# A change to a kernel

A Trainium2 kernel in raw Bass. Each change is traced through the code before it is run; then its result is given, and at the end why.

## The inputs

From the reference program:

~~~python
D_MODEL = 1024
BATCH = 1
SEQ = 512
DEPTH = 2
N_A_LAYERS = DEPTH // 2
N_B_LAYERS = DEPTH - N_A_LAYERS
A_HEADS = 8
A_HEAD_DIM = D_MODEL // A_HEADS
MOBA_BLOCK = 256
MOBA_TOPK = 3
MOBA_Q_CHUNK = 64
B_HEADS = 8
QK_NOPE_DIM = 128
QK_ROPE_DIM = 64
V_HEAD_DIM = D_MODEL // B_HEADS
Q_LORA_RANK = D_MODEL // 2
KV_LORA_RANK = D_MODEL // 4
MLA_Q_BLOCK = 128
D_FF = ((8 * D_MODEL // 3 + 255) // 256) * 256
ROPE_THETA = 10000.0
NORM_EPS = 1e-6
N_SUBLAYER_NORMS = 6
kernel_name = "yoco_moba_mla_macaron_sandwich"
_drawn_inputs = setup_inputs
def setup_inputs(seed: int = 0) -> dict:
    key = jax.random.key(seed)
    ks = jax.random.split(key, 20)
    def w(k, shape, fan_in):
        return jax.random.normal(k, shape, jnp.float32) * fan_in ** -0.5
    def gain(k, shape):
        return 1.0 + 0.02 * jax.random.normal(k, shape, jnp.float32)
    return {
        'x': jax.random.normal(ks[0], (BATCH, SEQ, D_MODEL), jnp.float32),
        'norm_gains': gain(ks[1], (DEPTH, N_SUBLAYER_NORMS, D_MODEL)),
        'ffn_w1': w(ks[2], (DEPTH, 2, D_MODEL, D_FF), D_MODEL),
        'ffn_w3': w(ks[3], (DEPTH, 2, D_MODEL, D_FF), D_MODEL),
        'ffn_w2': w(ks[4], (DEPTH, 2, D_FF, D_MODEL), D_FF),
        'moba_w_qkv': w(ks[5], (N_A_LAYERS, D_MODEL, 3 * A_HEADS * A_HEAD_DIM), D_MODEL),
        'moba_w_o': w(ks[6], (N_A_LAYERS, A_HEADS * A_HEAD_DIM, D_MODEL), A_HEADS * A_HEAD_DIM),
        'mla_w_dq': w(ks[7], (N_B_LAYERS, D_MODEL, Q_LORA_RANK), D_MODEL),
        'mla_q_norm': gain(ks[8], (N_B_LAYERS, Q_LORA_RANK)),
        'mla_w_uq': w(ks[9], (N_B_LAYERS, Q_LORA_RANK, B_HEADS * (QK_NOPE_DIM + QK_ROPE_DIM)), Q_LORA_RANK),
        'mla_w_o': w(ks[10], (N_B_LAYERS, B_HEADS * V_HEAD_DIM, D_MODEL), B_HEADS * V_HEAD_DIM),
        'kv_in_norm': gain(ks[11], (D_MODEL,)),
        'w_dkv_kr': w(ks[12], (D_MODEL, KV_LORA_RANK + QK_ROPE_DIM), D_MODEL),
        'kv_norm': gain(ks[13], (KV_LORA_RANK,)),
        'w_ukv': w(ks[14], (KV_LORA_RANK, B_HEADS * (QK_NOPE_DIM + V_HEAD_DIM)), KV_LORA_RANK),
    }
def setup_inputs(seed=0):
    import zlib
    import numpy as np
    out = dict(_drawn_inputs(seed))
    spreads = {}
    factors = {'mla_q_norm': 8.0, 'kv_in_norm': 5.434, 'kv_norm': 5.03}
    for name, (base, spread) in spreads.items():
        noise = np.random.default_rng([zlib.crc32(name.encode()), seed]).standard_normal(out[name].shape)
        drawn = base * np.exp(spread * noise) if base else spread * noise
        out[name] = jnp.asarray(drawn.astype(out[name].dtype))
    for name, factor in factors.items():
        out[name] = (out[name] * factor).astype(out[name].dtype)
    return out
~~~

## The kernel

This version passes the check below. Parts that the changes do not touch are left out, as marked.

~~~python
from contextlib import ExitStack
import concourse.bass as bass
from concourse import mybir
ALU = mybir.AluOpType
ACT = mybir.ActivationFunctionType
F32 = mybir.dt.float32
F32R = mybir.dt.float32r
AX_X = mybir.AxisListType.X
P = 128
SLOTS = 4
UT = 8
NEG = -3.0e38
def yoco_kernel(nc: bass.Bass, x, norm_gains, ffn_w1, ffn_w3, ffn_w2, moba_w_qkv, moba_w_o, mla_w_dq,
                mla_q_norm, mla_w_uq, mla_w_o, kv_in_norm, w_dkv_kr, kv_norm, w_ukv,
                rope_a, rope_r, out):
    _, S, D = x.shape
    L, _, _, FF = ffn_w1.shape
    KD = D // P
    KF = FF // P
    TS = S // P
    HEADS = moba_w_o.shape[1] // P
    QR = mla_w_dq.shape[2]
    KQ = QR // P
    KVR = kv_norm.shape[0]
    KK = KVR // P
    ROPE = w_dkv_kr.shape[1] - KVR
    HQ = P + ROPE
# ... lines 28 to 31 left out
    DOWN = [min(UT, KF - s) for s in range(0, KF, UT)]
    ND = len(DOWN)
    assert KD == UT and KF == 22 and ND == 3 and TS == 4 and HEADS == 8 and ROPE == 64 and KQ == 4 and KK == 2
    FS, KH = 6, KD // 2
    FAST = KF - FS
# ... lines 37 to 43 stand in the diff
    TAIL_FFN, TAIL_WO = (KD - 2, KD - 1), (KD - 4, KD - 3, KD - 2, KD - 1)
    VM = KQ + 2 * TS
    MLA_R = VM + 5 * (HEADS // 2)
# ... lines 47 to 50 left out
    U0 = [sum(len(s) for s in stages[:i]) for i in range(len(stages))]
    R0 = [sum(results[:i]) for i in range(len(stages))]
# ... lines 53 to 59 left out
    for st in FFN_STAGE:
# ... lines 61 to 67 left out
    (N_PRE0, N_F0, N_PRE1, N_MOBA, N_PRE2, N_F1, N_PRE3, N_CKV, N_F2, N_PRE4, N_CQ, N_MLA, N_PRE5, N_F3) = range(14)
# ... lines 69 to 87 left out
    SQ_SCALE = [D ** -0.5] * 14
# ... lines 89 to 100 left out
    with ExitStack() as ctx:
# ... lines 102 to 117 left out
        raw = sb("raw", [P, SLOTS, UT, P])
# ... lines 119 to 192 left out
        acc = [ctx.enter_context(nc.psum_tensor(f"acc{i}", [P, S], F32)) for i in range(4)]
# ... lines 194 to 204 left out
        V_UNITS, V_RES = 2 * KD // 2, 2 * TS
        def tail_banks(n, e):
            if n in POST_FFN:
                return ((acc[2], acc[3]), (sco[1], sco[2]))[e]
# ... lines 209 to 219 stand in the diff
        wo_bank = (acc[0], acc[1], sco[1], sco[2])
        def sem(name):
            return ctx.enter_context(nc.semaphore(name))
        raw_full = [sem(f"raw_full{i}") for i in range(SLOTS)]
# ... lines 224 to 226 left out
        first_lo = sem("first_lo")
# ... lines 228 to 231 left out
        w_lo = sem("w_lo")
        unit_done = sem("unit_done")
        head_psum = sem("head_psum")
        half_psum = sem("half_psum")
        evacuated = sem("evacuated")
# ... lines 237 to 279 left out
        latent_psum = sem("latent_psum")
# ... lines 281 to 292 left out
        cq_hi = sem("cq_hi")
        cq_lo = sem("cq_lo")
# ... lines 295 to 304 left out
        def piece_parts(b):
            parts, o = [], 0
# ... lines 307 to 326 left out
        def latent_part(i, a):
            g, c = divmod(i, TS)
            return oM[a][:, KH * g:KH * (g + 1), c * P:(c + 1) * P]
        def o_of(n, a):
            return oT[:, a, n] if n < HEADS else oM[a][:, n - HEADS]
        def query_key(n):
            return (qk_next[:, 0], qk_next[:, 1]) if n > HEADS and n % 2 else (qh[:], kh[:])
# ... lines 334 to 346 stand in the diff
                return {"k": (head_psum, 1), "q": (unit_done, mla_unit(0, 0) + 1)}[a]
            return {"q": (head_psum, h + 1), "k": (unit_done, mla_unit(h // 2, h) + 1)}[a]
        @block.sync
        def _(sp):
            def slot_free(u):
                if isinstance(u, int) and u < SLOTS:
                    return
                sp.wait_ge(w_lo, u - SLOTS + 1)
            def load(slot, j, src):
                n, w = src.shape[1], src.shape[2]
                sp.dma_start(raw[:, slot, j:j + n, 0:w], src).then_inc(raw_full[slot], 16)
            def rope_columns(even, odd):
                return ((0, even), (ROPE, odd))
            def kpn(w):
                return w.rearrange("(k p) n -> p k n", p=P)
            def ffn(st, layer, i):
# ... lines 363 to 368 left out
                if st == 0:
                    load_x(0)
                    for a, w in enumerate((w1, w3)):
                        sp.dma_start(raw[:, a, 0:KH], w[:, 0:KH, 0:P]).then_inc(first_in[a], 16)
# ... lines 373 to 404 left out
            def shared_kv():
                dkv = kpn(w_dkv_kr)
                plain(KV_U0, dkv, range(0, KVR, P))
                for part in range(2):
                    u = KV_U0 + KK + part
                    slot_free(u)
                    sp.dma_start(raw[:, u % SLOTS, 0:UT // 2, 0:ROPE],
                                 dkv[:, part * UT // 2:(part + 1) * UT // 2, KVR:KVR + ROPE]
                                 ).then_inc(raw_full[u % SLOTS], 16)
            def load_x(e):
                for c in range(HT * e, HT * (e + 1)):
                    sp.dma_start(xin[:, c], x[0, c * P:(c + 1) * P]).then_inc(x_in[c], 16)
            ffn(0, 0, 0)
            qkv = kpn(moba_w_qkv[0])
            for i in range(V_UNITS):
                g, j = divmod(i, KD // 2)
                slot_free(U0[1] + i)
                sp.dma_start(raw[:, i % SLOTS].rearrange("p (k h) n -> p k (h n)", k=2),
                             qkv[:, 2 * j:2 * j + 2, (2 * HEADS + VG * g) * P:(2 * HEADS + VG * (g + 1)) * P]
                             ).then_inc(raw_full[i % SLOTS], 16)
            plain(U0[1] + V_UNITS, qkv, [HEADS * P * a + P * h for h in range(HEADS) for a in range(2)])
            plain(U0[1] + 3 * HEADS, kpn(moba_w_o[0]), range(0, D, P))
            ffn(2, 0, 1)
            ffn(4, 1, 0)
# ... lines 429 to 451 stand in the diff
            for q in range(KD // 2):
                sp.wait_ge(copied_act, q + 1)
                sp.dma_start(ov[:, 0, :, 2 * P * q:2 * P * (q + 1)], xout[:, 0, :, 2 * P * q:2 * P * (q + 1)]
                             ).then_inc(stored, 16)
            for i in range(4):
                sp.wait_ge(copied_dve, i + 1)
                c, cols = out_part(i)
                sp.dma_start(ov[:, 1, c, cols], xout[:, 1, c, cols]).then_inc(stored, 16)
            sp.wait_ge(stored, 16 * KD)
# ... lines 461 to 506 left out
        def _(act):
            s = nc.scalar
            COPY, SQUARE, EXP, SILU = ACT.Copy, ACT.Square, ACT.Exp, ACT.Silu
# ... lines 510 to 516 left out
            def split(u):
                if u < NU:
                    split_hi(u % SLOTS, units[u][0], u, landed[u])
# ... lines 520 to 533 left out
            def tail_square(n, u_end, e, i):
# ... lines 535 to 539 left out
                s.activation(last_square(n, i)[:, half(e)], tail_banks(n, e)[i][:, half(e)], SQUARE,
                             scale=SQ_SCALE[n]).then_inc(sq_last, 1)
            def tail_y(n, e, i, g_post):
                y_tile(TAIL[n][i], tail_banks(n, e)[i], g_post, half(e))
            def x_hi(t, e, m, groups, gcol):
                group = [k for k, (a, b) in enumerate(groups) if a <= m < b][0]
                act.wait_ge(x_ready, X0[t] + len(groups) * e + group + 1)
                s.activation(xg[:, 0, m, half(e)], xT[:, m, half(e)], COPY,
                             scale=gains[:, gcol + m:gcol + m + 1]).then_inc(xhi_ready, 1)
            def x_squares(t, n, e):
# ... lines 550 to 552 left out
                for k in range(0, KD, KD // 2):
                    s.activation(sqs[:, k:k + KD // 2, half(e)], xT[:, k:k + KD // 2, half(e)], SQUARE,
                                 scale=SQ_SCALE[n]).then_inc(sq_ready, 1)
# ... lines 556 to 581 left out
            def ffn(st, n_post, g_pre, g_post, kv=None):
# ... lines 583 to 617 left out
                def tile_hi(f, i, slot, count, free):
                    dst, src = wh[:, min(i, 1)], raw[:, slot + min(i, 1)]
# ... lines 620 to 623 left out
                    if i == 2:
                        dst, src = wh[:].rearrange("p s k n -> p (s k) n")[:, 2 * UT:3 * UT + KH], ssum[:]
# ... lines 626 to 722 left out
            def probT_split(n, pieces):
                for b in pieces:
                    act.wait_ge(probT_psum, 3 * n + b + 1)
                    for src, at_ in piece_parts(b):
                        ins = s.activation(probT[:, 0, at_], src, COPY)
                    ins.then_inc(probT_hi, 1)
# ... lines 729 to 758 left out
            for e in range(2):
# ... lines 760 to 765 left out
                for m in range(KD):
# ... lines 767 to 774 left out
                    s.activation(xg[:, 0, m, half(e)], xT[:, m, half(e)], COPY,
                                 scale=gains[:, m:m + 1]).then_inc(xhi_ready, 1)
# ... lines 777 to 787 left out
            def values_hi(i):
# ... lines 789 to 794 left out
                s.activation(values_part(i, 0), att_banks[1][i][:].rearrange("p (h d) -> p h d", d=P), COPY,
                             scale=rtok[:, c:c + 1]).then_inc(v_hi, 1)
            def exchanged(h, i):
                exchange(evacuated, r + V_RES + 2 * h + i + 1, (rope_q, rope_k)[i])
            def rotated(h, i):
                act.wait_ge(roped, 2 * h + i + 1)
                if h:
                    act.wait_ge(score_psum, 3 * h)
                part((qh, kh)[i][:, 0], (rope_q, rope_k)[i][1][:])
# ... lines 804 to 825 left out
            for h in range(HEADS):
                if h:
                    probT_split(h - 1, (0, 1))
                if h + 1 < HEADS:
                    rotated(h + 1, 0)
# ... lines 831 to 847 stand in the diff
                    exchanged(h + 2, 0)
            probT_split(HEADS - 1, (0, 1, 2))
# ... lines 850 to 864 left out
            for w in (KV_U0 + KK, KV_U0 + KK + 1):
                act.wait_ge(raw_full[w % SLOTS], landed[w])
# ... lines 867 to 869 left out
            def kv_results():
                split(KV_U0 + 4)
                split(KV_U0 + 5)
                for i in range(KK):
                    act.wait_ge(evacuated, R0[KV_ST] + SLOTS + i + 1)
                    square(N_CKV, i, ck[:, i])
                act.wait_ge(evacuated, R0[KV_ST] + SLOTS + KK + 1)
                for i, o in ((ROPE, 0), (0, ROPE)):
                    s.activation(T[2][o:o + ROPE], T[1][i:i + ROPE], COPY).then_inc(kr_swapped, 1)
# ... lines 879 to 886 left out
            for i in range(KK):
                s.activation(ckT[:, 0, i], ck[:, i], COPY).then_inc(cq_hi, 1)
            s.activation(key_hi, ck[:, KK], COPY).then_inc(cq_hi, 1)
            def cq_hi_of(m):
                act.wait_ge(unit_done, u + m + 1)
                s.activation(cqT[:, 0, m], acc[m][:], COPY, scale=gains[:, G_Q + m:G_Q + m + 1]
                             ).then_inc(cq_hi, 1)
# ... lines 894 to 901 stand in the diff
            split(u + 5)
            cq_hi_of(1)
# ... lines 904 to 907 left out
            load_table(EXP)
            for i in range(TS):
# ... lines 910 to 918 stand in the diff
            def rotated(gg, i):
                act.wait_ge(roped, 2 * HEADS + 2 + gg)
                part(qrT[ROPE * i:ROPE * (i + 1), i], T[3][ROPE * i:ROPE * (i + 1)])
# ... lines 922 to 924 left out
            def query(h):
                direct("q", h, query_key(HEADS + h)[0][:, 0])
            def key(h):
                direct("k", h, query_key(HEADS + h)[1][:, 0])
# ... lines 929 to 934 stand in the diff
            rotated(0, 1)
            query(1)
            split(u + 11)
            split(u + 12)
            for h in range(HEADS):
                n, g = HEADS + h, h // 2 + 1
                even, odd = h % 2 == 0 and h + 2 < HEADS, h % 2 == 1 and h + 2 < HEADS
# ... lines 942 to 949 left out
                if h == 0:
                    key(1)
                if odd:
                    key(h + 1)
                softmax_exp(n)
# ... lines 955 to 966 stand in the diff
            o_split(2 * HEADS - 1)
            out_proj(u + KQ + 16, N_MLA, gain(1, 3, 0))
            x_update(X_MLA, N_MLA, gain(1, 3, 0), U0[6], gain(1, 4, 0), N_PRE5)
            split(U0[6] + 4)
# ... lines 971 to 983 left out
            for i in range(4):
                act.wait_ge(x_psum, KD + KD // 2 + i + 1)
                c, cols = out_part(i)
                s.activation(xout[:, 1, c, cols], xt_bank[i][:], COPY).then_inc(copied_act, 1)
        @block.vector
        def _(dve):
            v = nc.vector
            def split_lo(slot, tiles, u):
                dve.wait_ge(w_hi, u + 1)
                v.tensor_tensor(wl[:, slot, 0:tiles], raw[:, slot, 0:tiles], f32(wh[:, slot, 0:tiles]),
                                ALU.subtract).then_inc(w_lo, 1)
            def split(u):
                if u < NU:
                    split_lo(u % SLOTS, units[u][0], u)
# ... lines 998 to 1005 left out
            def add_square(n, i):
                dve.wait_ge(sq_ready, SQ0[n] + i + 1)
                dve.wait_ge(sumsq_added, A0[n] + i - 1)
                if i == 1 and n != N_CQ:
                    ins = v.scalar_tensor_tensor(out=sumsq[:], in0=sumsq[:], scalar=EPS / P, in1=square_buf(n, i)[:],
                                                 op0=ALU.add, op1=ALU.add)
                else:
                    ins = v.tensor_tensor(sumsq[:], sumsq[:], square_buf(n, i)[:], ALU.add)
                ins.then_inc(sumsq_added, 1)
# ... lines 1015 to 1102 left out
            def ffn(st, n_post, kv=None):
# ... lines 1104 to 1182 left out
                def tile_lo(w, i, slot):
                    dve.wait_ge(w_hi, w + i + 1)
                    if i == 2:
                        cols = slice(2 * UT, 3 * UT + KH)
                        dst, high = (b[:].rearrange("p s k n -> p (s k) n")[:, cols] for b in (wl, wh))
                        src = ssum[:]
                    else:
                        dst, high, src = wl[:, i], wh[:, i], raw[:, slot + i]
# ... lines 1191 to 1273 left out
            def part(n, dst, src):
                dve.wait_ge(part_hi, n + 1)
                v.tensor_tensor(dst[:, 1], src[:], f32(dst[:, 0]), ALU.subtract).then_inc(part_lo, 1)
# ... lines 1277 to 1281 left out
            def softmax_mask(n):
# ... lines 1283 to 1285 left out
                for c in range(TS):
                    bank, o = BANK[c]
# ... lines 1288 to 1302 stand in the diff
                    v.scalar_tensor_tensor(out=nmx[:], in0=mx[:], scalar=-1.0, in1=qscale[:],
                                           op0=ALU.mult, op1=ALU.mult).then_inc(nmx_ready, 1)
# ... lines 1305 to 1310 left out
            def probT_split(n, pieces):
                for b in pieces:
                    dve.wait_ge(probT_hi, 3 * n + b + 1)
                    for src, at_ in piece_parts(b):
                        ins = v.tensor_tensor(probT[:, 1, at_], src, f32(probT[:, 0, at_]), ALU.subtract)
                    ins.then_inc(probT_lo, 1)
            def o_split(n):
                dve.wait_ge(o_hi, n + 1)
                v.tensor_tensor(o_of(n, 1), aux[:], f32(o_of(n, 0)), ALU.subtract).then_inc(o_lo, 1)
# ... lines 1320 to 1374 left out
            def products(h, i):
                if h:
                    dve.wait_ge(part_lo, 2 * (h - 1) + i + 1)
                rope_products(u + V_UNITS + 2 * h + i + 1, att_banks[1][V_RES + 2 * h + i][:], cosR, sinR,
                              (rope_q, rope_k)[i])
            def rotated(h, i):
                part(2 * h + i, (qh, kh)[i], (rope_q, rope_k)[i][1])
# ... lines 1382 to 1397 left out
            for h in range(HEADS):
# ... lines 1399 to 1402 left out
                if h + 1 < HEADS:
                    rotated(h + 1, 0)
                    if h == 0:
                        rotated(1, 1)
# ... lines 1407 to 1421 stand in the diff
                    o_split(h - 1)
            probT_split(HEADS - 1, (0, 1, 2))
# ... lines 1424 to 1435 left out
            for w in (KV_U0 + KK, KV_U0 + KK + 1):
                dve.wait_ge(w_hi, w + 1)
                v.tensor_tensor(wh[:, w % SLOTS, 0:UT // 2, ROPE:2 * ROPE], raw[:, w % SLOTS, 0:UT // 2, 0:ROPE],
                                f32(wh[:, w % SLOTS, 0:UT // 2, 0:ROPE]), ALU.subtract).then_inc(w_lo, 1)
            def kv_results():
                split(KV_U0 + 4)
                split(KV_U0 + 5)
                for m in range(KK):
                    dve.wait_ge(unit_done, KV_U0 + m + 1)
                    v.tensor_tensor(ck[:, m], sco[1 + m][:], Rb[:], ALU.mult).then_inc(evacuated, 1)
                dve.wait_ge(unit_done, KV_U0 + KK + 2)
                dve.wait_ge(hid_ready, KF * FFN_STAGE[KV_ST] + 2)
                v.tensor_tensor(T[1][:], sco[0][:], Rb[:], ALU.mult).then_inc(evacuated, 1)
# ... lines 1449 to 1470 left out
            for i in range(KK):
                dve.wait_ge(cq_hi, i + 1)
                v.tensor_tensor(ckT[:, 1, i], ck[:, i], f32(ckT[:, 0, i]), ALU.subtract).then_inc(cq_lo, 1)
            dve.wait_ge(cq_hi, KK + 1)
            v.tensor_tensor(key_rest, ck[:, KK], f32(key_hi), ALU.subtract).then_inc(cq_lo, 1)
            dve.wait_ge(cq_lo, KK + 1)
            for i in range(2):
                v.tensor_scalar(key_lo[i], f32(key_rest), row_half[:, i:i + 1], None, ALU.mult).then_inc(cq_lo, 1)
            def cq_lo_of(m):
                dve.wait_ge(cq_hi, KK + 1 + m + 1)
                dve.wait_ge(sq_ready, SQ0[N_CQ] + m + 1)
                v.scalar_tensor_tensor(out=cqT[:, 1, m], in0=acc[m][:], scalar=gains[:, G_Q + m:G_Q + m + 1],
                                       in1=f32(cqT[:, 0, m]), op0=ALU.mult, op1=ALU.subtract
# ... lines 1484 to 1490 stand in the diff
            row_sums(xvar[:], 0).then_inc(r_ready, 1)
            cq_lo_of(0)
# ... lines 1493 to 1497 left out
            cq_lo_of(3)
            for i in range(TS):
# ... lines 1500 to 1508 stand in the diff
                v.tensor_tensor(dst[:, 1], att_banks[5][mla_rr[a, h]][:], f32(dst[:, 0]), ALU.subtract
                                ).then_inc(evacuated, 1)
                parts[0] += 1
            def products(gg):
                rope_products(mla_unit(gg) + 1, att_banks[5][mla_rr["r", gg]][:], cosT, sinT)
            def rotated(i):
                rows, beside = slice(ROPE * i, ROPE * (i + 1)), slice(ROPE * (1 - i), ROPE * (2 - i))
                dve.wait_ge(part_hi, parts[0] + 1)
                v.tensor_tensor(qrT[beside, i], T[3][rows], f32(qrT[rows, i]), ALU.subtract).then_inc(part_lo, 1)
                parts[0] += 1
            def query(h):
# ... lines 1520 to 1536 stand in the diff
                step(row_sums(var[:], 0))
                v.scalar_tensor_tensor(out=var[:], in0=xvar[:], scalar=EPS * QR / KVR, in1=var[:],
                                       op0=ALU.mult, op1=ALU.add).then_inc(var_ready, 1)
            def query_scale():
# ... lines 1541 to 1546 stand in the diff
                if h:
# ... lines 1548 to 1555 stand in the diff
                if odd:
                    rotated(0)
                    rotated(1)
                    key(h + 1)
                if even:
                    products(g)
                softmax_norm(n)
# ... lines 1563 to 1572 stand in the diff
            o_split(2 * HEADS - 1)
            out_proj(u + KQ + 16, N_MLA)
            x_update(X_MLA, N_MLA, gain(1, 4, 0), U0[6], R0[6])
            pre_norm(N_PRE5, U0[6])
# ... lines 1577 to 1594 left out
        def _(pe):
# ... lines 1596 to 1610 left out
            def mean(n, e=0, cols=range(TS), parts=None):
                pe.wait_ge(sumsq_added, A0[n + 1] - (LAST[n] - 1 if LAST[n] and e == 0 else 0))
                if LAST[n]:
                    pe.wait_ge(sq_last, SQ_LAST0[n] + LAST[n] * (e + 1))
                if EV0[n]:
                    pe.wait_ge(r_ready, EV0[n])
                if parts is None:
                    parts = [sumsq[:] if n in (N_CKV, N_CQ) else sqs[:, 0]]
                o = 0
                for c in cols:
                    for src in parts:
                        ins = t.transpose(norm_bank[e][:, o:o + P], src[:, c * P:(c + 1) * P], ident[:])
                        o += P
                ins.then_inc(var_psum, 1)
# ... lines 1625 to 1630 left out
            def post_mean(n, e):
                mean(n, e, range(HT * e, HT * (e + 1)), [sumsq[:], last_square(n, LAST[n] - 1)[:]])
            def post_spread(n, e):
                spread(n, e, range(HT * e, HT * (e + 1)))
            def unit(u, dst, moving, n=UT, **kw):
# ... lines 1636 to 1648 stand in the diff
                            ins.then_inc(unit_done, 1)
                    if after is not None:
# ... lines 1651 to 1657 left out
            def all_values(xg0, n_post, n_pre):
                u, r = U0[1], R0[1]
                pe.wait_ge(evacuated, r - LAST[n_post])
                for e in range(2):
                    for k in range(KD):
                        if e == 0:
                            pe.wait_ge(w_lo, u + k // 2 + 1)
                        pe.wait_ge(xg_ready, xg0 + KD * e + k + 1)
                        for c in range(HT * e, HT * (e + 1)):
# ... lines 1667 to 1676 stand in the diff
                            mean(n_pre)
                for e in range(2):
                    for k in range(KD):
                        w = u + KD // 2 + k // 2
                        pe.wait_ge(w_lo, w + 1)
# ... lines 1682 to 1691 left out
            def quad(st, xg0, n_post, n_pre, between=None):
                u, r = U0[st], R0[st]
# ... lines 1694 to 1700 stand in the diff
                        if not first and (p, k) == (1, 1):
                            mean(n_pre)
                        if not first and (p, k) == (1, 5) and n_pre != N_PRE4:
                            spread(n_pre)
                    return after
                for e in range(2):
                    for p in range(2):
                        if e == 0 and n_post is not None:
                            pe.wait_ge(evacuated, r - (LAST[n_post] if p == 0 else 0))
# ... lines 1710 to 1713 left out
            def shared_kv():
                pair(KV_U0, (sco[1], sco[2]), xkv, XG0[X_F1] + 2 * KD, slice(0, S), True, True)
                pe.wait_ge(r_ready, EV0[N_PRE3])
                for w, k0 in ((KV_U0 + KK, 0), (KV_U0 + KK + 1, UT // 2)):
                    pe.wait_ge(w_lo, w + 1)
# ... lines 1719 to 1724 left out
            def out_rows(q):
                pe.wait_ge(evacuated, R0[6] + results[6] - LAST[N_F3])
# ... lines 1727 to 1829 left out
            def att_dst(st, rr):
                if att_free[st][rr]:
                    pe.wait_ge(evacuated, R0[st] + att_free[st][rr])
                return att_banks[st][rr][:]
            def scores(n, rope=None):
# ... lines 1835 to 1837 left out
                else:
                    pe.wait_ge(evacuated, R0[1] + V_RES)
# ... lines 1840 to 1851 left out
            def prob_transposes(n, pieces):
                pe.wait_ge(prob_ready, TS * (n + 1))
                if n == 0:
                    pe.wait_ge(evacuated, R0[1] + V_RES + TS)
                for b in pieces:
                    if b == 1 and n >= HEADS:
                        key_last = min((n - HEADS + 1) // 2 * 2 + 1, HEADS - 1)
                        pe.wait_ge(evacuated, R0[5] + mla_rr["k", key_last] + 1)
# ... lines 1860 to 1867 left out
            def values(n):
                if n:
                    pe.wait_ge(o_lo, n)
# ... lines 1871 to 1877 stand in the diff
                        pe.wait_ge(probT_lo, 3 * n + j + 1)
                    w = max(TS - j, 2) * P
                    end = TOFF[j] + (TS - j) * P
                    ins = product(aux[:, S - w:S], v_h[:, j], v_l[:, j], probT[:, 0, end - w:end],
                                  probT[:, 1, end - w:end], j == 0, j == TS - 1)
                ins.then_inc(pv_psum, 1)
            def out_proj(st, u, r, n, heads, last_scores):
# ... lines 1885 to 1888 left out
                def heads_done(m, first, end):
                    if first == 0:
                        pe.wait_ge(w_lo, u + m + 1)
# ... lines 1892 to 1895 left out
                first, second = HEADS - 4, 0
# ... lines 1897 to 1899 left out
                else:
                    pe.wait_ge(o_lo, last - 2)
                    first, second = HEADS - 3, 3
# ... lines 1903 to 1925 left out
                for i, m in enumerate(TAIL_WO):
                    if i > 1:
                        pe.wait_ge(evacuated, att + i - 1)
                    if i:
                        pe.wait_ge(w_lo, u + m + 1)
                    else:
                        pe.wait_ge(wo_lo, POST_WO.index(n) + 1)
                    def rest_of_unit(k, i=i, m=m):
                        if (i, k) == (0, KH):
                            pe.wait_ge(w_lo, u + m + 1)
                    tiles(tail_banks(n, 0)[i][:, half(0)], (u + m) % SLOTS, 0, UT, heads_out(half(0)),
# ... lines 1937 to 1945 stand in the diff
            pe.wait_ge(const_ready, 3)
            def x_transposes(e):
                for c in range(HT * e, HT * (e + 1)):
                    pe.wait_ge(x_in[c], 16)
                for q in range(KD // 2):
# ... lines 1951 to 1957 left out
                    if e == 0 and q == 0:
                        pe.wait_ge(gains_in, 64)
                        t.transpose(acc[3][:, 0:NG], gin[0:NG, :], ident[0:NG, 0:NG]).then_inc(gains_psum, 1)
# ... lines 1961 to 1964 left out
            def qk_unit(h, i):
                rr = V_RES + 2 * h + i
# ... lines 1967 to 1988 left out
            def head_part(a, h):
                first, n = {"q": (0, KQ), "k": (KQ, KK)}[a]
                w = mla_unit(h // 2, h)
                pe.wait_ge(w_lo, w + 1)
# ... lines 1993 to 2007 stand in the diff
                    t.matmul(dst, ckT[:, 0, k, cols], w_l, start=False, stop=False)
                    ins = t.matmul(dst, ckT[:, 1, k, cols], w_h, start=False, stop=k == KK - 1)
# ... lines 2010 to 2018 stand in the diff
                pe.wait_ge(evacuated, r + max(mla_rr["q", h], mla_rr["k", h]) + 1)
                pe.wait_ge(part_lo, 2 * HEADS + h + 1)
                scores(HEADS + h, h % 2)
            for h in range(HEADS - 1):
                n, g = HEADS + h, h // 2 + 1
                if h:
# ... lines 2025 to 2031 stand in the diff
                if h + 2 < HEADS:
                    if h % 2:
# ... lines 2034 to 2049 left out
            for i in range(4):
                pe.wait_ge(copied_act, i + 1)
                rows_part(xt_bank[i], xT, i).then_inc(x_psum, 1)
                if i == 0:
                    post_mean(N_F3, 1)
                    pe.wait_ge(evacuated, R0[6] + results[6])
# ... lines 2056 to 2086 left out
~~~

## The check

Each version is built for the chip and then run in the instruction-level simulator with its race detector on. The run must end, and the outputs must be finite and agree with the reference within bounds. A version can fail by a data race, a semaphore race, a deadlock, NaN or inf, wrong values, a read of memory that it has not written, or a refusal by the build. The simulator fills memory that was never written with NaN and refuses most reads of bytes that still belong to an earlier tile.

## Change 1, to the kernel above

~~~diff
--- before.py
+++ after.py
@@ -37,7 +37,7 @@
     FFN_U = [(UT, 1)] * (2 * FS) + [(UT, 1), (UT, 1), (UT + KH, 0), (0, 0)] * FAST + [(n, 1) for n in DOWN] * KD
     MOBA_U = [(UT, 1)] * (3 * HEADS + KD)
     KV_U = [(UT, 1)] * KK + [(UT // 2, 1)] * 2
-    MLA_U = [(UT, 1)] * KQ + [(KH, 1)] * 4 + [(KQ, 2), (KQ + KK, 2), (KQ + KK, 2)] * (HEADS // 2) + [(UT, 1)] * KD
+    MLA_U = [(UT, 1)] * KQ + [(KH, 1), (KH, 1), (KQ, 2), (KH, 1), (KH, 1)] + ([(KQ + KK, 2)] * 2 + [(KQ, 2)]) * (HEADS // 2 - 1) + [(KQ + KK, 2)] * 2 + [(UT, 1)] * KD
     stages = [FFN_U, MOBA_U, FFN_U, [], FFN_U[:SLOTS] + KV_U + FFN_U[SLOTS:], MLA_U, FFN_U]
     KV_ST = 4
     KV_U0 = sum(len(s) for s in stages[:KV_ST]) + SLOTS
@@ -209,11 +209,11 @@
             return ((acc[2], acc[3], acc[0], acc[1]), (sco[1], sco[2], acc[2], acc[3]))[e]
         def last_square(n, i):
             return (T[1], T[2], T[0], Rb)[i]
-        mla_bank = {VM: sco[1], VM + 1: sco[2], VM + 2: acc[0], VM + 3: acc[1], VM + 4: acc[3]}
+        mla_bank = {VM + 1: sco[2], VM + 2: acc[0], VM + 3: acc[1], VM + 4: acc[3]}
         for i in range(VM + 5, MLA_R, 5):
             mla_bank.update({i: acc[0], i + 1: acc[1], i + 2: acc[0], i + 3: acc[1], i + 4: acc[3]})
         att_banks, att_free = {}, {}
-        for st, special in ((1, dict(enumerate((*acc, *sco, aux, *acc)))), (5, {**dict(enumerate((*acc, *sco, aux, *acc))), **mla_bank})):
+        for st, special in ((1, dict(enumerate((*acc, *sco, aux, *acc)))), (5, {**dict(enumerate((*acc, *sco, aux, acc[0], *acc[1:], sco[0]))), **mla_bank})):
             att_banks[st] = [special.get(rr, acc[rr if rr < 4 else rr % 2]) for rr in range(results[st] - WO_R)]
             att_free[st] = [max([i + 1 for i in range(rr) if att_banks[st][i] is b], default=0)
                             for rr, b in enumerate(att_banks[st])]
@@ -334,13 +334,20 @@
         def q_of(_):
             return lambda k: (cqT[:, 0, k], cqT[:, 1, k])
         mla_rr = {a: VM + i for i, a in enumerate((("r", 0), ("k", 0), ("q", 0), ("q", 1), ("k", 1)))}
+        mla_rr["r", 0] = KQ + TS
+        def latent_rr(i):
+            return KQ + i + (i >= TS)
+        def latent_unit(i):
+            return U0[5] + KQ + i + (i >= KK)
         for g in range(1, HEADS // 2):
             for a in (("r", g), *((a, h) for h in (2 * g, 2 * g + 1) for a in "qk")):
                 mla_rr[a] = VM + len(mla_rr)
         def mla_unit(gg, h=None):
+            if gg == 0 and h is None:
+                return U0[5] + KQ + KK
             return U0[5] + KQ + 4 + 3 * gg + (0 if h is None else 1 + h % 2)
         def mla_splits(h):
-            w = mla_unit(0)
+            w = mla_unit(0, 0) - 1
             return [w + i for i in ((5, 6), (7,), (8, 9), (10,), (11, 12), (13,), (14,), (15,))[h]]
         def head_result(a, h):
             if h == 0:
@@ -429,23 +436,31 @@
             plain(U0[5], kpn(mla_w_dq[0]), range(0, QR, P))
             uq, ukv = kpn(mla_w_uq[0]), kpn(w_ukv)
             per_head = w_ukv.rearrange("(k p) (h a d) -> p k h a d", p=P, h=HEADS, a=2)
-            for i in range(4):
-                u = U0[5] + KQ + i
-                slot_free(u)
-                sp.dma_start(raw[:, u % SLOTS, 0:KH], per_head[:, i % KK, KH * (i // KK):KH * (i // KK + 1), 1]
-                             ).then_inc(raw_full[u % SLOTS], 16)
-            u = U0[5] + KQ + 4
+            def load_latent(i):
+                w = latent_unit(i)
+                slot_free(w)
+                sp.dma_start(raw[:, w % SLOTS, 0:KH], per_head[:, i % KK, KH * (i // KK):KH * (i // KK + 1), 1]
+                             ).then_inc(raw_full[w % SLOTS], 16)
+            def load_rotated(g):
+                w = mla_unit(g)
+                slot_free(w)
+                for c, src in rope_columns(HQ * 2 * g + P, HQ * (2 * g + 1) + P):
+                    sp.dma_start(raw[:, w % SLOTS, 0:KQ, c:c + ROPE], uq[:, :, src:src + ROPE]
+                                 ).then_inc(raw_full[w % SLOTS], 16)
+            load_latent(0)
+            load_latent(1)
+            load_rotated(0)
+            load_latent(2)
+            load_latent(3)
             for g in range(HEADS // 2):
-                slot_free(u)
-                for c, src in rope_columns(HQ * 2 * g + P, HQ * (2 * g + 1) + P):
-                    sp.dma_start(raw[:, u % SLOTS, 0:KQ, c:c + ROPE], uq[:, :, src:src + ROPE]
-                                 ).then_inc(raw_full[u % SLOTS], 16)
-                u += 1
+                if g:
+                    load_rotated(g)
                 for h in (2 * g, 2 * g + 1):
-                    slot_free(u)
-                    load(u % SLOTS, 0, uq[:, :, HQ * h:HQ * h + P])
-                    load(u % SLOTS, KQ, ukv[:, :, 2 * P * h:2 * P * h + P])
-                    u += 1
+                    w = mla_unit(g, h)
+                    slot_free(w)
+                    load(w % SLOTS, 0, uq[:, :, HQ * h:HQ * h + P])
+                    load(w % SLOTS, KQ, ukv[:, :, 2 * P * h:2 * P * h + P])
+            u = mla_unit(HEADS // 2)
             plain(u, kpn(mla_w_o[0]), range(0, D, P))
             ffn(6, 1, 1)
             ov = out[0].rearrange("(e c p) d -> p e c d", p=P, c=HT)
@@ -831,17 +846,20 @@
                     if h == 0:
                         rotated(1, 1)
                     split(u + 13 + 2 * h)
+                else:
+                    probT_split(h - 1, (2,))
                 softmax_exp(h)
                 if h == HEADS - 1:
                     split(u + 27)
-                if h:
+                elif h:
                     probT_split(h - 1, (2,))
-                    if h + 1 < HEADS:
-                        exchanged(h + 1, 1)
-                if h + 1 < HEADS:
+                    exchanged(h + 1, 1)
+                if h + 2 < HEADS:
                     split(u + 14 + 2 * h)
-                    if h:
-                        rotated(h + 1, 1)
+                if h and h + 1 < HEADS:
+                    rotated(h + 1, 1)
+                if h == HEADS - 2:
+                    split(u + 26)
                 if h:
                     o_split(h - 1)
                 if h + 2 < HEADS:
@@ -894,8 +912,8 @@
                 square(N_CQ, m, acc[m][:])
             def latent_hi(i):
                 g, c = divmod(i, TS)
-                act.wait_ge(*((latent_psum, (TS - 1) * g + c + 1) if c < TS - 1 else (unit_done, u + KQ + KK * (g + 1))))
-                s.activation(latent_part(i, 0), att_banks[5][KQ + i][:].rearrange("p (h d) -> p h d", d=P), COPY
+                act.wait_ge(*((latent_psum, (TS - 1) * g + c + 1) if c < TS - 1 else (unit_done, latent_unit(KK * g + KK - 1) + 1)))
+                s.activation(latent_part(i, 0), att_banks[5][latent_rr(i)][:].rearrange("p (h d) -> p h d", d=P), COPY
                              ).then_inc(v_hi, 1)
             split(u + 4)
             cq_hi_of(0)
@@ -910,9 +928,6 @@
                 latent_hi(i)
             split(u + 8)
             split(u + 9)
-            for i in range(TS, 2 * TS):
-                latent_hi(i)
-            split(u + 10)
             def exchanged(gg, i):
                 act.wait_ge(evacuated, r + mla_rr["r", gg] + 1)
                 exchange_head(ROPE * i)
@@ -929,6 +944,9 @@
             probT_zeros()
             exchanged(0, 0)
             exchanged(0, 1)
+            split(u + 10)
+            for i in range(TS, 2 * TS):
+                latent_hi(i)
             key(0)
             query(0)
             rotated(0, 0)
@@ -955,12 +973,12 @@
                 if odd:
                     query(h + 2)
                     key(h + 2)
+                for w in mla_splits(h):
+                    split(w)
                 if even:
                     exchanged(g, 0)
                     exchanged(g, 1)
                     query(h + 2)
-                for w in mla_splits(h):
-                    split(w)
                 if h:
                     o_split(n - 1)
             probT_split(2 * HEADS - 1, (0, 1, 2))
@@ -1288,15 +1306,11 @@
                     diag = sco[bank][:, o + c * P:o + (c + 1) * P]
                     ins = v.tensor_tensor(diag, diag, mask[:], ALU.add)
                 step(ins)
-            def softmax_max(n, scale=None, among=None):
+            def softmax_max(n):
                 for c in range(TS):
-                    if among is not None and c == TS - 1:
-                        among()
                     bank, o = BANK[c]
                     ins = v.tensor_reduce(mx[:, c:c + 1], sco[bank][:, o:o + (c + 1) * P], AX_X, ALU.max)
                 step(ins)
-                if scale is not None:
-                    scale()
                 if n < HEADS:
                     v.tensor_scalar(nmx[:], mx[:], -A_SCALE, None, ALU.mult).then_inc(nmx_ready, 1)
                 else:
@@ -1407,15 +1421,19 @@
                     split(u + 13 + 2 * h)
                     if h:
                         products(h + 1, 1)
+                else:
+                    probT_split(h - 1, (2,))
                 softmax_norm(h)
                 if h == HEADS - 1:
                     split(u + 27)
-                if h:
+                elif h:
                     probT_split(h - 1, (2,))
-                if h + 1 < HEADS:
+                if h + 2 < HEADS:
                     split(u + 14 + 2 * h)
-                    if h:
-                        rotated(h + 1, 1)
+                if h and h + 1 < HEADS:
+                    rotated(h + 1, 1)
+                if h == HEADS - 2:
+                    split(u + 26)
                 if h + 2 < HEADS:
                     products(h + 2, 0)
                 if h:
@@ -1484,7 +1502,7 @@
                                        ).then_inc(evacuated, 1)
             def latent_lo(i):
                 dve.wait_ge(v_hi, V_RES + i + 1)
-                v.tensor_tensor(latent_part(i, 1), att_banks[5][KQ + i][:].rearrange("p (h d) -> p h d", d=P),
+                v.tensor_tensor(latent_part(i, 1), att_banks[5][latent_rr(i)][:].rearrange("p (h d) -> p h d", d=P),
                                 f32(latent_part(i, 0)), ALU.subtract).then_inc(evacuated, 1)
             split(u + 4)
             dve.wait_ge(var_psum, EV0[N_PRE4] + 1)
@@ -1500,9 +1518,6 @@
                 latent_lo(i)
             split(u + 8)
             split(u + 9)
-            for i in range(TS, 2 * TS):
-                latent_lo(i)
-            split(u + 10)
             def direct(a, h, dst):
                 dve.wait_ge(*head_result(a, h))
                 dve.wait_ge(part_hi, parts[0] + 1)
@@ -1520,17 +1535,6 @@
                 direct("q", h, query_key(HEADS + h)[0])
             def key(h):
                 direct("k", h, query_key(HEADS + h)[1])
-            parts = [2 * HEADS]
-            products(0)
-            key(0)
-            for m in range(1, KQ):
-                add_square(N_CQ, m)
-            query(0)
-            rotated(0)
-            rotated(1)
-            query(1)
-            split(u + 11)
-            split(u + 12)
             def query_var():
                 dve.wait_ge(var_psum, EV0[N_CQ] + 1)
                 dve.wait_ge(r_ready, EV0[N_PRE4] + 1)
@@ -1541,6 +1545,22 @@
                 dve.wait_ge(rtok_ready, RT0[N_CQ] + 1)
                 v.tensor_scalar(qscale[:], rtok[:], B_SCALE * (QR / KVR) ** 0.5, None, ALU.mult).then_inc(r_ready, 1)
                 dve.wait_ge(r_ready, EV0[N_CQ] + 1)
+            parts = [2 * HEADS]
+            products(0)
+            for m in range(1, KQ):
+                add_square(N_CQ, m)
+            split(u + 10)
+            for i in range(TS, 2 * TS):
+                latent_lo(i)
+            key(0)
+            query_var()
+            query(0)
+            rotated(0)
+            rotated(1)
+            query(1)
+            split(u + 11)
+            split(u + 12)
+            query_scale()
             for h in range(HEADS):
                 n, g = HEADS + h, h // 2 + 1
                 even, odd = h % 2 == 0 and h + 2 < HEADS, h % 2 == 1 and h + 2 < HEADS
@@ -1548,8 +1568,8 @@
                     probT_split(n - 1, (0,))
                 softmax_mask(n)
                 if h == 0:
-                    query_var()
-                    softmax_max(n, query_scale, lambda: key(1))
+                    softmax_max(n)
+                    key(1)
                 else:
                     softmax_max(n)
                     probT_split(n - 1, (1, 2))
@@ -1563,10 +1583,10 @@
                 if odd:
                     query(h + 2)
                     key(h + 2)
-                for i, w in enumerate(mla_splits(h)):
-                    if i == 1 and even:
-                        query(h + 2)
+                for w in mla_splits(h):
                     split(w)
+                if even:
+                    query(h + 2)
                 if h:
                     o_split(n - 1)
             probT_split(2 * HEADS - 1, (0, 1, 2))
@@ -1636,13 +1656,14 @@
                 pe.wait_ge(w_lo, u + 1)
                 tiles(dst, u % SLOTS, 0, n, moving, **kw).then_inc(unit_done, 1)
             def pair(u, banks, buf, xg0, cols, done, streamed, after=None):
-                pe.wait_ge(*((w_lo, u + 2) if u else (first_lo, 2)))
                 for k in range(UT):
-                    if u == 0 and k == KH:
-                        pe.wait_ge(w_lo, 2)
                     if streamed:
                         pe.wait_ge(xg_ready, xg0 + k + 1)
                     for a in range(2):
+                        if k == 0:
+                            pe.wait_ge(*((w_lo, u + a + 1) if u else (first_lo, a + 1)))
+                        if u == 0 and k == KH:
+                            pe.wait_ge(w_lo, a + 1)
                         ins = product(banks[a][:, cols], wh[:, (u + a) % SLOTS, k], wl[:, (u + a) % SLOTS, k],
                                       buf[:, 0, k, cols], buf[:, 1, k, cols], k == 0, k == UT - 1)
                         if k == UT - 1 and done:
@@ -1667,10 +1688,10 @@
                             ins = values_product(att_banks[1][c], k // 2, k, c, k == 0, k == KD - 1)
                             if k == KD - 1 and c < TS - 1:
                                 ins.then_inc(values_psum, 1)
+                            if (e, k, c) == (0, 1, 0):
+                                post_mean(n_post, 1)
                         if e and k % 2:
                             ins.then_inc(unit_done, 1)
-                        if (e, k) == (0, 0):
-                            post_mean(n_post, 1)
                         if (e, k) == (0, 3):
                             post_spread(n_post, 1)
                         if (e, k) == (1, 6):
@@ -1694,7 +1715,7 @@
                 def among(p, e):
                     def after(k):
                         first = e == 0
-                        if first and n_post is not None and (p, k) == (0, 1):
+                        if first and n_post is not None and (p, k) == (0, 2):
                             post_mean(n_post, 1)
                         if first and n_post is not None and (p, k) == (0, UT - 1):
                             post_spread(n_post, 1)
@@ -1871,7 +1892,7 @@
                 if n < HEADS:
                     pe.wait_ge(evacuated, R0[1] + TS * (n // VG + 1))
                 else:
-                    pe.wait_ge(evacuated, R0[5] + KQ + TS * ((n - HEADS) // KH + 1))
+                    pe.wait_ge(evacuated, R0[5] + latent_rr(TS * ((n - HEADS) // KH + 1) - 1) + 1)
                 v_h, v_l = values_of(n)
                 for j in range(TS):
                     if j < 3:
@@ -1937,9 +1958,9 @@
                           before=rest_of_unit).then_inc(half_psum, 1)
                 for i, m in enumerate(TAIL_WO):
                     def first_norm(k, i=i):
-                        if (i, k) == (0, 3):
+                        if (i, k) == (0, 6):
                             post_mean(n, 0)
-                        if (i, k) == (1, 1):
+                        if (i, k) == (1, 3):
                             post_spread(n, 0)
                     pe.wait_ge(evacuated, att + i + 3)
                     unit(u + m, tail_banks(n, 1)[i][:, half(1)], heads_out(half(1)), before=first_norm)
@@ -1993,15 +2014,15 @@
                 if a == "k" and h % 2 and h > 1:
                     pe.wait_ge(probT_lo, 3 * (HEADS + h - 3) + 2)
                 return tiles(att_dst(5, mla_rr[a, h]), w % SLOTS, first, n, q_of(h) if a == "q" else from_x(ckT))
-            pe.wait_ge(cq_lo, KK)
-            for i in range(4):
+            def latent_values(i):
                 g, k = divmod(i, KK)
-                w = u + KQ + i
+                w = latent_unit(i)
                 pe.wait_ge(w_lo, w + 1)
                 for c in range(TS):
                     if (i, c) == (0, TS - 1):
                         pe.wait_ge(r_ready, EV0[N_PRE4] + 1)
-                    dst = att_banks[5][KQ + TS * g + c] if k else att_dst(5, KQ + TS * g + c)
+                    rr = latent_rr(TS * g + c)
+                    dst = att_banks[5][rr] if k else att_dst(5, rr)
                     dst, cols = dst[:].rearrange("p (h d) -> p h d", d=P), slice(c * P, (c + 1) * P)
                     w_h, w_l = wh[:, w % SLOTS, 0:KH], wl[:, w % SLOTS, 0:KH]
                     t.matmul(dst, ckT[:, 0, k, cols], w_h, start=k == 0, stop=False)
@@ -2010,9 +2031,16 @@
                     if k == KK - 1 and c < TS - 1:
                         ins.then_inc(latent_psum, 1)
                 ins.then_inc(unit_done, 1)
+            pe.wait_ge(cq_lo, KK)
+            latent_values(0)
+            latent_values(1)
             pe.wait_ge(cq_lo, KK + 3)
             unit(mla_unit(0), att_dst(5, mla_rr["r", 0]), q_of(0), KQ)
+            latent_values(2)
+            latent_values(3)
             head_part("k", 0).then_inc(head_psum, 1)
+            pe.wait_ge(evacuated, r + latent_rr(TS - 1) + 1)
+            mean(N_CQ)
             head_part("q", 0).then_inc(unit_done, 1)
             head_part("q", 1).then_inc(head_psum, 1)
             def mla_scores(h):
@@ -2025,7 +2053,6 @@
                     prob_transposes(n - 1, (0,))
                 mla_scores(h)
                 if h == 0:
-                    mean(N_CQ)
                     head_part("k", 1).then_inc(unit_done, 1)
                 else:
                     prob_transposes(n - 1, (1, 2))
~~~

### Trace

1. The hunks, in order.
 - `MLA_U`: the rotated unit of group 0 moves between the two latent pairs, and the repeated bracket now lists heads first.
 - `mla_bank` and the stage-5 `special` list: result VM leaves the map; result 11 becomes `sco[0]`, and result 7 stays `acc[0]`.
 - New `latent_rr`, `latent_unit`, `mla_rr["r", 0]`, `mla_unit(0)`; `mla_splits` takes a new base.
 - SP loads are reordered to match.
 - ACT and DVE, MOBA loop: the order of `split`, `rotated` and `probT_split` at the last heads.
 - ACT and DVE, MLA: `latent_hi`/`latent_lo` 4 to 7 come after the rotated products; `query_var` and `query_scale` come before the head loop; splits precede `query`.
 - PE: `pair` waits per unit; `post_mean`/`post_spread` sit later; latent, rotated and `mean(N_CQ)` are reordered.

2. Units. The new list is KQ=4 of (8,1), then (4,1),(4,1),(4,2),(4,1),(4,1), then three times [(6,2),(6,2),(4,2)], then (6,2),(6,2), then 8 of (8,1). The old count was 4+4+12+8=28; the new is 4+5+9+2+8=28. By index: 4,5 latent; 6 rotated 0; 7,8 latent; 9,10 heads 0,1; 11 rotated 1; 12,13 heads; 14 rotated; 15,16; 17; 18,19; 20 onward `w_o`.
 `mla_unit(0)`=4+2=6. `mla_unit(0,0)`=4+4+0+1=9, `mla_unit(0,1)`=10, `mla_unit(1)`=11, `mla_unit(4)`=20. `latent_unit` gives 4,5,7,8. All agree with the list. The second number is the DMA count: rotated 2, heads 2, latent 1, as loaded.

3. `mla_splits`: the old base was `mla_unit(0)`=8; the new is 9-1=8. The splits are 13,14;15;16,17;18;19,20;21;22;23, unchanged. Units 4 to 12 are split before the loop in order on both engines: 4 to 7 unprinted or unchanged, then 8, 9, 10, 11, 12.

4. Results. `VM`=4+8=12. `mla_rr["r",0]`=KQ+TS=8; `latent_rr` gives 4..7, then 9..12. k0 is 13, q0 14, q1 15, k1 16. The later loop uses `VM + len(mla_rr)`; the dict still has five entries, since "r",0 is overwritten, so r1=17. Counts match `MLA_R`=12+20=32.
 Evacuation order on DVE: cq 0..3, latent 0..3 (4..7), products(0) (8), latent 4..7 (9..12), key 0 (13), query 0 (14), query 1 (15), key 1 (16). `rotated` increments `part_lo` and leaves `evacuated` alone. Does `products` add exactly one to `evacuated`? It did so at index 12 before. Order holds.

5. Banks in stage 5. The base enumeration is acc0..3 at 0..3, sco0..2 at 4..6, aux at 7, acc0 at 8, acc1..3 at 9..11, sco0 at 12. `(*acc, *sco, aux, acc[0], *acc[1:], sco[0])` has 4+3+1+1+3+1=13 entries, so step 1's indices for that list are corrected. VM=12 is therefore `sco[0]`, VM+1=13 `sco[2]`, 14 acc0, 15 acc1, 16 acc3.
 Rotated 0 (8) uses acc0, last held by result 0, so `att_free`=1. Is cq 0 in acc0 read by ACT's square and `cq_hi` too? `cq_lo_of` waits on `cq_hi` and `sq_ready` before its increment, so evacuated 1 covers them. Latents at 9,10,11 use acc1..3 with `att_free` 2,3,4, covered alike. Latent 12 in sco0 has `att_free` 5: result 4 was sco0, and its evacuation follows `v_hi`. k0 in sco2 waits for 7.
 q0 at 14 in acc0 has `att_free` 9 (result 8). `rope_products` for result 8 reads acc0, and ACT's `exchanged` also reads something after `evacuated` ≥ 9. `exchange_head(ROPE*i)` lies in left-out lines; the wait on evacuation makes it read the T product, as `part` later reads `T[3]`. q1 at 15 in acc1 has `att_free` 10; k1 at 16 in acc3 has 12.

6. Scores of head 8 write `sco[...]`. Is sco0 (latent 12) evacuated? `mla_scores(0)` waits for `evacuated` ≥ r+max(14,13)+1=15, above 13. sco2 (13) is covered at 14, sco1 (5) at 6. Then `values(8)` writes aux and waits for `latent_rr(3)+1`=8, past aux result 7; for n-HEADS≥4 it waits for `latent_rr(7)+1`=13. Correct.

7. `mean(N_CQ)` moved earlier: it transposes `sumsq` into `norm_bank[0]`, whose definition is left out. PE waits for `evacuated` ≥ r+`latent_rr(3)`+1=8, the aux result, which points to aux as the bank. Inside `mean`, `sumsq_added` ≥ A0[N_CQ+1] needs DVE's `add_square` 1..3, which now follow `products(0)`. Next user of aux: `values(8)`, after `probT_lo` of n=8, after the norm chain. DVE's `query_var` reads the bank before `query(0)`, in DVE order before mask 8.

8. Deadlock trace of the new start.
 - PE: latent 0, 1 (`w_lo` for 4, 5), rotated (6, `cq_lo` KK+3, cq evacuated via `q_of`'s unprinted waits), latent 2, 3 (7, 8), k0 (9), mean, q0 (9), q1 (10).
 - DVE: latent_lo 0..3, split 8, 9, products(0), adds, split 10, latent 4..7, key 0, `query_var`, query 0, rotated, query 1, splits 11, 12, `query_scale`.
 - Split 8 needs slot 0 free: ACT's hi write waits for unit 4 done; split 9 for unit 5, split 10 for unit 6, all issued by PE earlier. Latent_lo 4..7 need units 7, 8, split before. key 0 needs unit 9, split before. mean needs the adds, earlier on DVE. `query_var` needs mean, which follows k0 and evacuated 8. q1 needs `w_lo` of 10, earlier than key 0. Split 11 needs unit 7, split 12 unit 8, done.
 - `query_scale` waits for `rtok_ready`: produced by Pool after `var_ready`. Pool's place for that is in unprinted lines, formerly reached while DVE sat inside `softmax_max` of head 0.

9. Does Pool reach that rtok step without something DVE does after `query_scale`? ACT after query 1 runs split 11, 12 and the loop top: lines 942 to 949, then `if h == 0: key(1)`, then `softmax_exp(0)`. Formerly DVE's order was `query_var`, maxima with `key(1)` among them, then scale. ACT's `key(1)` needs `head_result("k",1)`=unit 10 done. PE issues `head_part("k",1)` after `mla_scores(0)`, whose `part_lo`, evacuation and w_lo come from DVE before `query_scale`; acc3 result 11 is evacuated too. So ACT's `key(1)` hi part completes without anything DVE does after `query_scale`. Pool's step waits for `var_ready`, which DVE's `query_var` raises before `query_scale`. No cycle.

10. `part_hi` order. DVE counts parts: key 0, query 0, rotated 0, 1, query 1, key 1. ACT issues key 0, query 0, rotated 0, then rotated 1, query 1, key 1. In the loop both keep rotated, key h+1 for odd; for even, query(h+2) comes after the splits on both. The odd path is query, key on both.
 Even h=0: splits 13, 14 now precede query 2. Split 13 needs unit 9 done (q0), split 14 unit 10 done (k1). h=2: splits 16, 17 need 12, 13; is 13 done before query 4? Head 3's k and q come at odd h=1 or h=2 as before: formerly DVE did split 16, query 4, split 17, and ACT query then splits.

11. Would PE, before finishing unit 13, need the evacuation of query 4? PE's loop lines 2034 to 2049 are left out. Unit 13's last part is `head_part("k",3)`, by the pattern `unit_done` with key for odd heads; DVE's `key(h+1)` at odd h=1 waits for k2, while `key(3)` comes from `key(h + 2)` at h=1. That is before h=2 begins on DVE, so unit 13 is complete by then. For h=4 splits 19, 20 need 15, 16; `key(5)` was taken at h=3. For h=0 split 14 needs unit 10, and `key(1)` is taken before. All close.

12. `rotated(0)` at `exchanged`: ACT now waits `evacuated` ≥ 9 before split 10. DVE products(0) precedes its own split 10, so both advance. ACT's hi for latents 4..7 follows, and `v_hi` order is unchanged.

13. MOBA reorder, h=7: ACT does `probT_split(6,(2,))` before `softmax_exp`; DVE before `softmax_norm`. PE's transposes of head 6 precede, needing `prob_ready` of 6, not of 7. `split(u+26)` at h=6 now follows `rotated(7,1)` on both engines, and `split(u+27)` stays at h=7. Old `split(u+14+2h)` at h=6 was 26: the same set. For rotated(7,1) does PE need w_lo of 26? qk units for head 7 are 22, 23, split earlier. Part order stays rotated 0, 1.

14. `pair`: per-unit waits at k=0, and at u=0,k=4 `w_lo` ≥ a+1. `first_lo` ≥ a+1 presumes unit-order increments by DVE. Since a=1 now waits after a=0's product, the total wait is the same. Semaphore counts fed in order by one engine's compute instructions are exact. At u=0 the first k≥4 product of a=0 needs `w_lo` 1. Sound.

15. `post_mean` moved into the c loop after (0,1,0), and in `quad` to k=2; `out_proj` to 6 and (1,3). Does an interposed transpose break an accumulation? Its bank is the norm bank, distinct from the `att_banks[1]` accumulators open there; previously it sat between k steps of the same open groups. `spread` at (0,7) in `among` and at (0,3) in `all_values` still follows. In `out_proj`, post_spread at (1,3) follows (0,6).

16. The riskiest access is q0 into acc0 after the rotated result, closed by `att_free`=9. Nothing printed fails; left-out lines (`exchange_head`, Pool's rtok place, `norm_bank`) leave some doubt. Forecast: the version runs to the end with right values.

Verdict before the run: it passes the check (chance of passing: 77 in 100).

### Result

The version failed with a data race.

~~~text
RaceCondition: Single-core race (core 0)
READ(cqT_98) without proper synchronization with prior op WRITE(cqT_98) which is Activation instruction #931, but this READ is only synchronized with Activation instructions through #930.
Prior Instruction I-2553 : ACT Activation wait:S[unit_done]>=339 out=[dt.float32r@cqT_98_set+1024:[[4096, 128], [1, 512]]] in=[dt.float32@acc2_set:[[512, 128], [1, 512]], 0, dt.float32@gains_67_set+106:[[128, 128], [1, 1]], 0] func=ActivationFunctionType.Copy  update:S[cq_hi]++1
Current Instruction I-12741 :  PE Matmult out=[dt.float32@acc0_set:[[512, 128], [1, 512]]] in=[dt.float32r@cqT_98_set+1024:[[4096, 128], [1, 512]], dt.float32r@wh_53_set+2304:[[4096, 128], [1, 128]]] start_tensor_calc=False stop_tensor_calc=False tile_size=(128, 128) tile_position=(0, 0) 
~~~

## Trying a fix

The PE matmul reads `cqT` at offset 1024, the high half of chunk 2, which ACT #931 writes in `cq_hi_of(2)`: it waits for `unit_done` 339, and u is 336. PE is ordered only after ACT #930. Formerly the latent results 8 to 11, in acc0 to acc3, came first, and their `att_dst` waits took `evacuated` up to r+4. `MLA_U` and the PE reorder put the rotated unit after results 4 to 7, so its acc0 gives only r+1, and `q_of(0)` waits for nothing. A repair must leave both halves of all four chunks ordered. `evacuated` at R0[5]+KQ does: each `cq_lo_of` increments it after waiting for `cq_hi`. A `cq_hi` wait would miss the low halves. Later `q_of` readers follow this wait on PE.

~~~diff
--- before.py
+++ after.py
@@ -2036,4 +2036,5 @@
             latent_values(1)
             pe.wait_ge(cq_lo, KK + 3)
+            pe.wait_ge(evacuated, R0[5] + KQ)
             unit(mla_unit(0), att_dst(5, mla_rr["r", 0]), q_of(0), KQ)
             latent_values(2)
~~~

The wait orders every `cqT` write, high and low, before the rotated unit. It should not deadlock: `cq_lo_of(3)` precedes `latent_lo`, `products(0)` and the square additions on DVE, and needs only the four down-projection units that PE has finished. No count changes. The remaining risk is a second fault hidden behind this race, likely around the moved `mean(N_CQ)`, the `T` buffers or Pool's left-out rtok step; the printed orders there look closed, so passing is favoured. Chance of passing: 80 in 100.

The patched version passed the check.

The run confirms that one wait on PE removes the race, and the check finds no second fault; the patched version was not run on a chip. The patch cures the fault and keeps the new order. It gives up one possible overlap: the products for k = 0 now wait for all four columns. A wait per column, through the `before` argument that `unit` takes in `out_proj`, should mend it too; that was not run, and `tiles`, which acts on `before`, is left out.

## Why change 1 failed

A bank wait orders operand data only up to its own count, and `unit` adds nothing but a wait on `w_lo`. Before the change the rotated result was also guarded by its own bank: in `sco[1]`, whose last holder was result 5, it asked for `evacuated` r + 6, past all four cq results. The Trainium skill's architecture overview says that engines synchronize only through semaphores, so a chip may read stale columns (not run).

The trace in hindsight. Step 8 went wrong: "cq evacuated via `q_of`'s unprinted waits". `q_of` is printed in full and holds no wait. The ordering was assumed where the definition could be read.

Step 5 had the needed number, `att_free`=1 for result 8. It used it only to free bank acc0, never asking whether r + 1 covers columns 1 to 3 of `cqT`. Running the waits of latents 0 and 1 would have added nothing: results 4 to 7 are first uses of their banks, with `att_free` 0. The waits for r + 2 to r + 4 belong to results 9 to 11, which PE now reaches only after the rotated unit.

Step 16 repeats the error: "Nothing printed fails", and it names q0's bank as the riskiest access, though the operand of the moved unit was open.

To carry over. When a matmul unit moves ahead of others on PE, list the waits it now passes before, and check every operand column it reads against what remains. A bank-reuse wait orders operand data only as far as its count reaches.
